# A change to a kernel

A Trainium2 kernel in raw Bass. Each change is traced through the code before it is run; then its result is given, and at the end why.

## The inputs

From the reference program:

~~~python
D_MODEL = 1024
BATCH = 1
SEQ = 512
DEPTH = 2
MEM_LEN = 256
EPS = 1e-6
SSM_HEADS = 16
SSM_HEAD_DIM = 64
D_SSM = SSM_HEADS * SSM_HEAD_DIM
SSM_GROUPS = 4
SSM_STATE = 128
SSM_CONV = 4
SSM_CHUNK = 128
CONV_CH = D_SSM + 2 * SSM_GROUPS * SSM_STATE
MLA_HEADS = 16
QK_NOPE = 64
QK_ROPE = 32
V_DIM = 64
Q_LORA = 384
KV_LORA = 256
D_ATTN = MLA_HEADS * V_DIM
ROPE_THETA = 10000.0
Q_BLOCK = 128
D_MIX = D_SSM + D_ATTN
_O1 = D_SSM
_O2 = _O1 + CONV_CH
_O3 = _O2 + SSM_HEADS
_O4 = _O3 + Q_LORA
_O5 = _O4 + KV_LORA
D_IN = _O5 + QK_ROPE
IN_SPLITS = (_O1, _O2, _O3, _O4, _O5)
MEM_HEADS = 4
MEM_HEAD_DIM = D_MODEL // MEM_HEADS
D_FF = 2816
FFN_CONV = 3
CTX_LEN = 256
GRID_W = 64
N_MIXERS = 3
HEAD_DIM = 64
N_HEADS = D_MODEL // HEAD_DIM
N_KV_HEADS = max(1, N_HEADS // 4)
NA_WIN_H = 8
NA_WIN_W = 16
NA_QCOLS = 16
NA_KCOLS = NA_QCOLS + NA_WIN_W
SWA_RADIUS = 128
D_FF_2 = ((8 * D_MODEL // 3 + 127) // 128) * 128
CONV_W = 3
RMS_EPS = 1e-6
NEG_INF = -1e30
def setup_inputs(seed=0):
    out = dict(first_inputs(seed))
    for name, value in second_inputs(seed + 1).items():
        if name != "x":
            out[name + "_2"] = value
    return out
def setup_inputs(seed=0):
    import zlib
    import numpy as np
    out = dict(_drawn_inputs(seed))
    spreads = {}
    factors = {'ssm_norm': 3.758,
     'q_norm': 4.401,
     'attn_out_norm': 3.351,
     'norm_mem_q': 8.0,
     'norm_mem_kv': 8.0,
     'norm_ffn': 3.464,
     'ffn_conv_b': 3.363,
     'g_attn_2': 8.0,
     'g_ffn_2': 6.501,
     'na_g_q_2': 8.0,
     'na_g_k_2': 8.0,
     'na_rpb_2': 6.698,
     'swa_g_q_2': 8.0,
     'swa_g_k_2': 8.0,
     'swa_sink_2': 8.0,
     'ffn_conv_b_2': 6.983}
    for name, (base, spread) in spreads.items():
        noise = np.random.default_rng([zlib.crc32(name.encode()), seed]).standard_normal(out[name].shape)
        drawn = base * np.exp(spread * noise) if base else spread * noise
        out[name] = jnp.asarray(drawn.astype(out[name].dtype))
    for name, factor in factors.items():
        out[name] = (out[name] * factor).astype(out[name].dtype)
    return out
~~~

## The kernel

This version passes the check below. Parts that the changes do not touch are left out, as marked.

~~~python
from contextlib import ExitStack
import numpy as np
import concourse.bass as bass
from concourse import mybir
F32 = mybir.dt.float32
F32R = mybir.dt.float32r
I32 = mybir.dt.int32
ALU = mybir.AluOpType
ACT = mybir.ActivationFunctionType
AX = mybir.AxisListType
P = 128
SEQ, CTX, DM = 512, 256, 1024
LAYERS = 2
KD = DM // P
QB = SEQ // P
# ... lines 16 to 20 left out
NOPE, ROPE, VD = 64, 32, 64
QL, KVL = 384 // P, 256 // P
MLA_HEADS, PAIRS = 16, 8
MEM = 256
MEM_HEADS = 4
FF = 2816 // P
FTAPS = 3
HEADS, HD, KV_HEADS = 16, 64, 4
# ... lines 29 to 69 left out
    at, tile, split, chunk = {}, 0, 0, 0
# ... lines 71 to 78 left out
def columns():
    at, n = {}, 0
    def add(name, k):
        nonlocal n
        at[name] = n
# ... lines 84 to 88 left out
                        ("a_log", 1), ("b_mod", 6 * KD), ("g_attn", KD), ("g_ffn", KD), ("gq", 1), ("gk", 1),
                        ("f2conv_w", FTAPS * 2 * FF), ("f2conv_b", 2 * FF)):
            add((name, l), k)
# ... lines 92 to 98 stand in the diff
FOLD_AT = SIN_AT + SEQ
SQUARE = 32
N_CONST = FOLD_AT + 2 * P - SQUARE
MLA_SCALE = (NOPE + ROPE) ** -0.5
def build(nc, a_stream, a_x, a_mem, a_ctx, a_pos, a_cols, a_const, a_bias, a_mod, a_out):
    L, n_tiles = place_linears()
    COL, n_cols = columns()
    with ExitStack() as stack:
# ... lines 107 to 110 left out
        def rounded(name, shape):
            return nc.alloc_sbuf_tensor_at(name + "_parts", shape, F32R, offset=place[name])
# ... lines 113 to 128 left out
        ARENA = 23040
        arena = sb("arena", [P, ARENA])
        assert all(place[name] % LINE == 0 for name in ("ring", "x", "h", "ctx", "hc", "sq", "conv", "rstd", "lines", "quarters", "arena"))
        const = sb("const", [P, N_CONST])
# ... lines 133 to 141 left out
        inv2 = sb("inv2", [P, 2, 2])
        raw2 = sb("raw2", [P, 2, 2])
        esink = sb("esink", [P, 2, 2])
        inv_row = sb("inv_row", [P, P])
# ... lines 146 to 150 left out
        inv_t = sb("inv_t", [P, 2, QB])
        decay_a = sb("decay_a", [16, 1])
        nsink = sb("nsink", [P, HEADS])
# ... lines 154 to 159 stand in the diff
            n = int(np.prod(shape))
            assert at + n <= ARENA
            v = of[:, at:at + n]
# ... lines 163 to 166 left out
            return cut(at, *shape, of=arena_parts)
        def K(name):
            return const[:, CONST_AT[name]:CONST_AT[name] + P]
# ... lines 170 to 175 stand in the diff
        small = cut(12288, SMALL, SEQ)
        qT = cut(15872, 4, SEQ)
        kT = cut(17920, 4, SEQ)
# ... lines 179 to 208 left out
        last512 = cut_parts(ARENA - SEQ, SEQ)
        rest_mix = [quarters_parts[:, k, :] for k in range(4)] + chunks_at(15872)[:4]
        rest_mq, rest_ffn, rest_ssm = chunks_at(0), chunks_at(FF * SEQ), chunks_at(4096)
        o_high, oc_high, z_high = cut_parts(0, KD, SEQ), cut_parts(16384, KD, CTX), cut_parts(8192, KD, SEQ)
        rest_na = [quarters_parts[:, k, :] for k in range(4)] + [lines_parts[:, k, :] for k in range(3)] + [last512]
        rest_na_ctx = [cut_parts(12288 + k * CTX, CTX) for k in range(KD)]
        rest_ctx = [lines_parts[:, k // 2, k % 2 * CTX:(k % 2 + 1) * CTX] for k in range(6)] + [last512[:, :CTX], last512[:, CTX:]]
# ... lines 216 to 220 left out
        v2_swa = cut(7168, 6, KV_HEADS * HD)
# ... lines 222 to 228 left out
        S = {}
        for name in ("mem_in", "pos_in", "cols_in", "const_in", "tables_in", "ctx_in", "stored", "tile_used", "lin_free",
                     "sq_ready", "sq_added", "norm_mm", "mixed", "squared_gain", "final_done", "turned_sum", "spread", "var_ready", "std_ready", "newton", "rstd_ready", "normed", "modded",
                     "conv_base", "conv_tap", "xbc_ready", "silu_ready", "glu_ready",
                     "h_half", "h_ready", "raw_half", "raw_used", "tile_half", "half_ready", "rest_ready", "gh_ready", "g_ready", "ang", "trig", "rope_done", "kpe_mul", "kpe_ready", "q_proj", "q_evac", "k_evac", "v_evac", "o_evac",
                     "mla_inv", "mla_pn", "sc_done", "biased", "max_raw", "nm_ready", "p_done", "ri_ready", "pn_done", "pt_done",
# ... lines 235 to 242 stand in the diff
        bias_in = [sem(f"bias_in{i}") for i in range(2)]
        mod_landed = [sem(f"mod_landed{i}") for i in range(MOD_TILES)]
        x_in = [sem(f"x_in{k}") for k in range(KD)]
        def wait(eng, name, value):
            if not isinstance(value, int) or value > 0:
                eng.wait_ge(S[name] if isinstance(name, str) else name, value)
# ... lines 249 to 259 left out
        class Norm:
            def __init__(self, n_chunks, width, features, exact=False, bank=4, pooled=False, tail=1, halves=True, turned=None, columns=1, slots=conv):
# ... lines 262 to 270 left out
                self.turned0 = sum(m.turned is not None for m in norms)
# ... lines 272 to 301 left out
        def pre_rest_dve(dve, pre, chunks):
            for k in chunks:
                dve.wait_ge(S["pre_high"], pre.at + k + 1)
                dve.scalar_tensor_tensor(out=pre.rest[k], in0=x[:, k, :], scalar=pre.gain_of(k), in1=pre.high[k].bitcast(F32),
                                         op0=ALU.mult, op1=ALU.subtract).then_inc(S["pre_rest"], 1)
# ... lines 307 to 334 left out
        def norm_pe(pe, nm, only=None):
# ... lines 336 to 442 left out
        def high_act(act, nm, high, shift=None, moved=None, chunks=None):
            for k in chunks or range(nm.n):
# ... lines 445 to 452 left out
                else:
                    act.activation(to, of_, ACT.Copy).then_inc(S["half_ready"], 1)
# ... lines 455 to 518 left out
        def highs(act, lin, then={}):
# ... lines 520 to 629 left out
        def linear_each(eng, lin, op, half=None, tail=False, head=1, ahead=0):
# ... lines 631 to 651 left out
        def rows_pe(pe, lin, lhs, n_tok, width, ready=lambda k: (), hook={}, after=None, bank=0):
            per = TILE // width
            for t in range(lin.tiles):
# ... lines 655 to 659 left out
                for kk in range(per):
# ... lines 661 to 663 left out
                    part = slice(kk * width, (kk + 1) * width)
# ... lines 665 to 680 left out
        def rows_act(act, lin, n_tok, width, dst, then={}, bank=0):
            per = KD * width // TILE
            for t in range(lin.tiles):
# ... lines 684 to 686 left out
                if t % per == per - 1:
                    act.wait_ge(S["tile_used"], lin.split0 + t + 1)
                    at = bank + t // per * n_tok
                    act.activation(dst(t // per), ps[:, at:at + n_tok, :width], ACT.Copy).then_inc(S["lin_free"], 1)
# ... lines 691 to 703 left out
        def heads_of(a):
            return slice(a * HD, (a + 1) * HD)
        def att_pe(pe, A, p, half, par, first, last, fill={}):
# ... lines 707 to 725 left out
            def values(un, u0, n):
# ... lines 727 to 729 left out
                blocks = un["w"] // P
# ... lines 731 to 756 left out
        def att_dve(dve, A, p, half, par, first, last, then={}):
            def top(un, u0, n):
# ... lines 759 to 763 left out
                for i, (lo, hi, add) in enumerate(un["add"]):
                    part = psf[:, A.scores[n % 2] + lo:A.scores[n % 2] + hi]
                    dve.tensor_tensor(part, part, add, ALU.add).then_inc(S["biased"], 1)
                if un["add"]:
                    dve.wait_ge(S["biased"], un["biased"])
                dve.tensor_reduce(nmax[:, c], sc, AX.X, ALU.max, negate=True).then_inc(S["nm_ready"], 1)
            def normalise(un, u0, n):
                c = slice(n % 4, n % 4 + 1)
                dve.wait_ge(S["p_done"], u0 + (n + 1))
                dve.reciprocal(inv_of[:, c], psum_of[:, c]).then_inc(S["ri_ready"], 1)
                dve.wait_ge(S["ri_ready"], un["pn"])
# ... lines 775 to 786 left out
        def att_act(act, A, p, half, par, first, last, then={}):
# ... lines 788 to 814 left out
        MLA_UNITS, MEM_UNITS, NA_UNITS, SWA_UNITS = 2 * QB, MEM_HEADS * QB, QB + CTX // P, QB
# ... lines 816 to 818 left out
        U_NA = LAYERS * per_layer
        U_SWA = U_NA + PAIRS * NA_UNITS
        B_MLA = [l * PAIRS * MLA_UNITS for l in range(LAYERS)]
        B_NA = LAYERS * PAIRS * MLA_UNITS
        B_SWA = B_NA + PAIRS * QB
        INV_NA = LAYERS * MEM_UNITS
        INV_SWA = INV_NA + PAIRS * NA_UNITS
# ... lines 826 to 849 left out
        def lat_high_act(act, l, k):
            if k == 0:
                act.wait_ge(S["normed"], N[l]["kv"].done)
                act.wait_ge(S["dt_d"], 15 * (l + 1))
            act.activation(lat_high[k], small[:, k, :], ACT.Copy).then_inc(S["lat_high"], 1)
        def mw_high_act(act, l, p, section):
# ... lines 856 to 863 left out
            act.activation(mw_high[section], ring[:, t % RING, slice(*SECTIONS[section])], ACT.Copy).then_inc(S["mw_high"], 1)
        def mla_rests_pool(pool, l, p):
            t = L["mla", l].tile0 + 2 * p
            for section in range(len(SECTIONS)):
# ... lines 868 to 870 left out
                pool.tensor_tensor(mw_rest[section], ring[:, t % RING, slice(*SECTIONS[section])], mw_high[section].bitcast(F32), ALU.subtract)                    .then_inc(S["raw_used" if section == 2 else "mw_rest"], 1)
# ... lines 872 to 918 left out
        def mla_pe(pe, l):
            units = mla_units(l)
            first = U_MLA[l]
            pe.wait_ge(S["normed"], N[l]["kv"].done)
# ... lines 923 to 981 left out
        def mla_dve(dve, l):
# ... lines 983 to 987 left out
            def top(un):
                dve.wait_ge(S["sc_done"], un.at + 1)
                edge = un.scores[:, un.b * P:un.w]
                dve.tensor_tensor(edge, edge, K("causal"), ALU.add).then_inc(S["biased"], 1)
                dve.wait_ge(S["biased"], un.biased)
# ... lines 993 to 1018 left out
        def mla_act(act, l):
            units = mla_units(l)
            lin = L["mla", l]
            def evac_k(p):
# ... lines 1023 to 1028 left out
                act.activation(kT[0:64, 2 * par + 1, :], ps[64:P, 0, :], ACT.Copy).then_inc(S["k_evac"], 1)
            def evac_v(p):
# ... lines 1031 to 1034 left out
                act.activation(vT[:, par * QB:(par + 1) * QB, :].rearrange("p b (t d) -> p b t d", t=3)[:, :, 0:3:2, :],
                               ps[:, 1, :].rearrange("p (b a d) -> p b a d", b=QB, a=2), ACT.Copy).then_inc(S["v_evac"], 1)
# ... lines 1037 to 1041 left out
            def copy(un):
# ... lines 1043 to 1045 left out
                act.activation(un.probT, un.turned, ACT.Copy).then_inc(S["pt_ready"], 1)
# ... lines 1047 to 1063 left out
        def mla_squares_pool(pool, nm, l):
# ... lines 1065 to 1074 left out
            for k in range(QL + KVL):
                pool.wait_ge(S["lat_high"], l * (QL + KVL) + k + 1)
                pool.tensor_tensor(lat_rest[k], small[:, k, :], lat_high[k].bitcast(F32), ALU.subtract).then_inc(S["lat_rest"], 1)
# ... lines 1078 to 1268 left out
        def ssd_dve(dve, l):
# ... lines 1270 to 1273 left out
            for j in range(KD):
                dve.wait_ge(S["xs_t"], l * KD + j + 1)
                dve.tensor_tensor(xd[:, :, j * P:(j + 1) * P].rearrange("p c (h d) -> p c h d", h=2),
                                  ps[:, j % 2, :].rearrange("p (c h d) -> p c h d", c=QB, h=2),
                                  tcol(0, CC, 2 * j, 2).unsqueeze(3).to_broadcast([P, QB, 2, 64]), ALU.mult).then_inc(S["xd_evac"], 1)
            for g in range(GROUPS):
                dve.wait_ge(S["cb_done"], l * GROUPS + g + 1)
                dve.tensor_tensor(cbm[:, g, :].rearrange("p (c n) -> p c n", c=QB), ps[:, 4 + g % 2, :].rearrange("p (c n) -> p c n", c=QB),
                                  K("lower").unsqueeze(1).to_broadcast([P, QB, P]), ALU.mult).then_inc(S["cb_evac"], 1)
            for g in range(GROUPS):
# ... lines 1284 to 1290 left out
                for c in (1, 2):
                    dve.wait_ge(S["prev_step"], p0 + 2 * c - 1)
                    end = c * P + P - 1
                    dve.tensor_tensor(prevs[:, c, :].rearrange("p (r d) -> p r d", r=4), prevs[:, c - 1, :].rearrange("p (r d) -> p r d", r=4),
                                      ecs[:, :, end:end + 1].to_broadcast([P, 4, 64]), ALU.mult).then_inc(S["prev_step"], 1)
# ... lines 1296 to 1345 left out
        at = 0
# ... lines 1347 to 1354 left out
        def taps_dve(dve, lin, base0, taps0, width, taps, then=None, half=None, head=1):
# ... lines 1356 to 1371 left out
        def up_act(act, lin, key_w, key_b, base_tap, pair0, width, down, then=None, head=1, pre=None):
# ... lines 1373 to 1418 left out
        D_AT, at = {}, 0
# ... lines 1420 to 1451 left out
        def g_high_act(act, key, pair0, width, n):
            if n < L[key].tiles:
# ... lines 1454 to 1457 left out
                act.activation(g_high[t][:, :, :width], glu[:, 2 * pair:2 * pair + 2, :width], ACT.Copy).then_inc(S["gh_ready"], 1)
        def split_input(eng, key, width, n):
            if n < L[key].tiles:
                pair, t = n % PAIRS_G, (L[key].tile0 + n) % 2
                eng.wait_ge(S["gh_ready"], D_AT[key] + n + 1)
                eng.tensor_tensor(g_rest[t][:, :, :width], glu[:, 2 * pair:2 * pair + 2, :width],
                                  g_high[t][:, :, :width].bitcast(F32), ALU.subtract).then_inc(S["g_ready"], 1)
        def down_act(act, key, pair0, width, then={}):
# ... lines 1466 to 1495 left out
        def down_pool(pool, key, then={}, inputs=None):
# ... lines 1497 to 1517 left out
        STEPS = 4 * MOD_TILES
# ... lines 1519 to 1525 left out
        def mod_tile_dve(dve, l, g, j):
            at = group_at(l, g)
            dve.wait_ge(mod_landed[j], at * 16 + 16)
            for kk in range(2):
                for v in range(2):
                    n, k = 4 * j + 2 * kk + v, 2 * j + kk
                    part, last = mod_tile[j][:, kk, :], n >= STEPS - 2
# ... lines 1533 to 1535 left out
                    if n < 2:
                        dve.tensor_scalar(mod_acc[v], part, cond[:, k, v:v + 1], None, ALU.mult).then_inc(S["mod_step"], 1)
# ... lines 1538 to 1545 left out
        def mod_fold_dve(dve, l, g):
            at = group_at(l, g)
            dve.wait_ge(S["mod_turned"], at + 1)
            wait(dve, "mod_ready", l)
            to = mod_sums[:, g, :] if isinstance(g, int) else mod_sums[:, bass.ds(g, 1), :].rearrange("p g n -> p (g n)")
            dve.tensor_reduce(to, mod_turned.rearrange("p (b n) -> p b n", n=SQUARE), AX.X, ALU.add).then_inc(S["mod_folded"], 1)
        def mod_sum_pe(pe, l):
            pe.wait_ge(S["mod_folded"], MOD_GROUPS * (l + 1))
            wait(pe, "mod_ready", l)
# ... lines 1555 to 1559 left out
        def mod_add_dve(dve, l):
            dve.wait_ge(S["mod_summed"], l + 1)
            bias = cols[:, COL["b_mod", l]:COL["b_mod", l] + 6 * KD].rearrange("p (g q) -> p g q", q=4)
            dve.tensor_tensor(mod[:, l, :, :].rearrange("p (g q) v -> p g q v", q=4), ps[:, 7, 0:2 * 4 * MOD_GROUPS].rearrange("p (g v q) -> p g q v", v=2, q=4),
                              bias.unsqueeze(3).to_broadcast([P, MOD_GROUPS, 4, 2]), ALU.add).then_inc(S["mod_ready"], 1)
        def mod_gain_dve(dve, l):
            dve.wait_ge(S["mod_ready"], l + 1)
            for w, (key, sc) in enumerate((("g_attn", SC1), ("g_ffn", SC2))):
                g = cols[:, COL[key, l]:COL[key, l] + KD].unsqueeze(2).to_broadcast([P, KD, 2])
                dve.scalar_tensor_tensor(out=gain[:, l, w, :, :], in0=mod[:, l, sc:sc + KD, :], scalar=1.0, in1=g, op0=ALU.add,
                                         op1=ALU.mult).then_inc(S["gain_ready"], 1)
            dve.wait_ge(S["gain_ready"], 2 * (l + 1))
# ... lines 1572 to 1605 left out
        def o_high_act(act, at, evac, value, to, of_):
            act.wait_ge(S[evac], value)
            act.activation(to, of_, ACT.Copy).then_inc(S["o_high"], 1)
        def o_rest_dve(dve, at, top, to, of_):
            dve.wait_ge(S["o_high"], at + 1)
            dve.tensor_tensor(to, of_, top.bitcast(F32), ALU.subtract).then_inc(S["o_rest"], 1)
        def out_tile(n):
            return n // 8 * 4 + n % 4, n % 8 >= 4
        def out_pe(pe, l, hook={}):
            lin = L["out", l]
            wait(pe, "lin_free", lin.chunk0)
            for n in range(lin.tiles):
# ... lines 1618 to 1622 left out
                for k in range(KD):
                    if n == 0:
                        pe.wait_ge(S["o_rest"], O_OUT[l] + k + 1)
# ... lines 1626 to 1638 left out
        def out_residual_dve(dve, l, to, then={}):
# ... lines 1640 to 1644 left out
                    dve.tensor_tensor(to[:, m, :], to[:, m, :], ps[:, m % 4, :], ALU.add).then_inc(S["lin_free"], 1)
# ... lines 1646 to 1661 left out
        def mem_dve(dve, l):
            def out(hd):
                at = 2 * (hd % 2)
                dve.wait_ge(S["mo_high"], l * MEM_HEADS + hd + 1)
                dve.tensor_tensor(h_parts[:, 2 * hd:2 * hd + 2, :], ps[:, at:at + 2, :], o_high[:, 2 * hd:2 * hd + 2, :].bitcast(F32),
                                  ALU.subtract).then_inc(S["mo_evac"], 1)
            att_dve(dve, mem_pass(l), 0, 0, 0, True, True, {QB * hd + 7: lambda hd=hd: out(hd) for hd in range(MEM_HEADS - 1)})
            out(MEM_HEADS - 1)
        def mem_act(act, l):
            def out(hd):
                act.wait_ge(S["pv_done"], U_MEM[l] + (hd + 1) * QB)
                at = 2 * (hd % 2)
                act.activation(o_high[:, 2 * hd:2 * hd + 2, :], ps[:, at:at + 2, :], ACT.Copy).then_inc(S["mo_high"], 1)
            att_act(act, mem_pass(l), 0, 0, 0, True, True, {QB * hd + 6: lambda hd=hd: out(hd) for hd in range(MEM_HEADS - 1)})
            out(MEM_HEADS - 1)
        N = []
# ... lines 1678 to 1695 left out
        QK_AT, at = {}, 0
# ... lines 1697 to 1700 left out
        def qk_pe(pe, key, rhs, width, ready=lambda k: (), also=None, after=None, midway=None, finish=True):
            q0 = QK_AT[key]
            def hook(i, j):
                m = i * 4 + j
                pe.wait_ge(S["qsq_ready"], q0 + m + 1)
                if not (isinstance(i, int) and q0 + m < 2):
                    pe.wait_ge(S["qstd_ready"], q0 + i * 4 + (j - 1))
                pe.matmul(ps[:, 4 + j % 2, :width], K("blocks"), sq[:, j, :width], start=True, stop=True).then_inc(S["qsq_mm"], 1)
# ... lines 1709 to 1712 left out
        def qk_act(act, key, width, scaled, behind_first=None):
            q0 = QK_AT[key]
            scale, bias = (1.0, "hd_eps") if scaled else (1.0 / HD, "eps")
            def op(i, j, m):
                if not (isinstance(i, int) and i == 0):
                    act.wait_ge(S["qsq_mm"], q0 + i * 4 + (j - 3))
                act.activation(sq[:, j, :width], ps[:, j, :width], ACT.Square).then_inc(S["qsq_ready"], 1)
                act.wait_ge(S["qsq_mm"], q0 + m + 1)
                if not (isinstance(i, int) and q0 + m < 2):
                    act.wait_ge(S["qrstd_ready"], q0 + i * 4 + (j - 1))
                act.activation(root_of[j % 2][:, :width], ps[:, 4 + j % 2, :width], ACT.Sqrt, bias=col(bias), scale=scale).then_inc(S["qstd_ready"], 1)
# ... lines 1724 to 1726 left out
        def qk_dve(dve, key, width, dst, gain_of, then=None, half=None):
            q0 = QK_AT[key]
            def op(i, j, m):
                dve.wait_ge(S["lin_free"], L[key].chunk0 + m)
                dve.wait_ge(S["qstd_ready"], q0 + m + 1)
                dve.reciprocal(rstd[:, :width], root_of[j % 2][:, :width]).then_inc(S["qrstd_ready"], 1)
                dve.wait_ge(S["qrstd_ready"], q0 + m + 1)
# ... lines 1734 to 1741 left out
        TURNED, VALUES, INVERSE = 5 * 512, 7 * 512, 4 * 512
        class Duo:
# ... lines 1744 to 1750 left out
            def block_done(self, n):
                un = self.units[n]
                return un.block if un.heads[-1] == 1 else None
            def scores(self, n):
                un, at = self.units[n], n % 2 * 1024
                return psf[:, at:at + un.step * len(un.heads)].rearrange("p (a k) -> p a k", a=len(un.heads))[:, :, 0:un.w]
            def turned(self, n):
                un = self.units[n]
                return psf[:, TURNED:TURNED + un.step * len(un.heads)].rearrange("p (a k) -> p a k", a=len(un.heads))[:, :, 0:un.w]
# ... lines 1760 to 1770 left out
        def duo_pe(pe, D):
            def scores(n):
                un = D.units[n]
                wait(pe, "p_done", D.u0 + n - 1)
                for lo, hi, key in un.of.k:
                    for i, a in enumerate(un.heads):
                        for at, end in ((lo, hi),) if hi <= 512 or lo >= 512 else ((lo, 512), (512, hi)):
                            mm = pe.matmul(D.scores(n)[:, i, at:end], un.of.q(heads_of(a)), k2[heads_of(a), un.of.kv, key + at - lo:key + end - lo],
                                           start=True, stop=True)
                mm.then_inc(S["sc_done"], 1)
            def turn(n):
                pe.wait_ge(S["p_done"], D.u0 + n + 1)
                wait(pe, "pt_ready", D.u0 + n)
                un = D.units[n]
                for i in range(len(un.heads)):
                    for b in range(un.w // P):
                        mm = pe.transpose(D.turned(n)[:, i, b * P:(b + 1) * P], D.cut(D.prob, n)[:, i, b * P:(b + 1) * P], ident)
                mm.then_inc(S["pt_done"], 1)
            def values(n):
                v = D.block_done(n)
# ... lines 1791 to 1801 stand in the diff
                pe.wait_ge(S["pt_ready"], D.u0 + n + 1)
                for b in range(block.w // P):
                    for a in range(2):
                        pT = D.cut(D.probT, n)[:, a, :] if block.w <= 512 else D.cut(D.probT, n - 1 + a)[:, 0, :]
                        mm = pe.matmul(psf[heads_of(a), VALUES:VALUES + P], block.v(b, a), pT[:, b * P:(b + 1) * P],
# ... lines 1807 to 1812 stand in the diff
            scores(1)
            for name, value in D.turn_ready:
                wait(pe, name, value)
            for n in range(N):
                if n >= 2:
                    values(n - 2)
                if n + 2 < N:
                    scores(n + 2)
                turn(n)
            values(N - 2)
            values(N - 1)
        def duo_exps_act(act, D, n):
            un = D.units[n]
            act.wait_ge(S["nm_ready"], D.u0 + n + 1)
            wait(act, "pt_done", D.u0 + n - 1)
            wait(act, "ri_ready", D.inv0 + un.block - 1)
            for i, a in enumerate(un.heads):
                ins = act.activation(D.cut(D.prob, n)[:, i, :], D.scores(n)[:, i, :], ACT.Exp, bias=top2[:, un.block % 2, a:a + 1],
                                     accum_out=sum2[:, un.block % 2, a:a + 1])
            ins.then_inc(S["p_done"], 1)
        def duo_copy_act(act, D, n):
            act.wait_ge(S["pt_done"], D.u0 + n + 1)
# ... lines 1835 to 1840 stand in the diff
            dve.tensor_copy(inv_row[:, :], psf[:, INVERSE:INVERSE + P]).then_inc(S["inv_row"], 1)
            dve.wait_ge(S["inv_row"], at)
            dve.wait_ge(S["pv_done"], D.v0 + v + 1)
            dve.tensor_tensor(block.to, block.view(psf[:, VALUES:VALUES + P]), block.view(inv_row[:, :]), ALU.mult).then_inc(S[D.evac], 1)
        def na_blocks():
            out = []
            for p in range(PAIRS):
                cols_of = lambda a, p=p: slice(p * P + a * HD, p * P + (a + 1) * HD)
# ... lines 1849 to 1869 left out
        NA = Duo(U_NA, INV_NA, na_blocks(), na_prob, na_probT, "na_evac", [("lin_free", L["v", 0].chunk0 + 1)],
                 [("lin_free", L["v", 0].freed)], {4: ("shifted", 4)})
        NA.v0 = U_NA
        def na_bias(pool, p):
            for a in range(2):
                pool.dma_start(bias_of[p % 2][:, a, :, :], a_bias[2 * p + a]).then_inc(bias_in[p % 2], 16)
        def na_pool(pool):
            pool.wait_ge(S["tile_used"], L["v", 0].split0 + L["v", 0].tiles)
            for half in range(2):
                pool.wait_ge(S["lin_free"], L["v", 0].chunk0 + half + 1)
                cs = slice(half * 512, half * 512 + 512)
                pool.tensor_copy(v2_shifted[0:64, :, cs], v2[64:P, 0:3, cs]).then_inc(S["shifted"], 1)
                pool.tensor_copy(v2_shifted[64:P, :, cs], v2[0:64, 1:4, cs]).then_inc(S["shifted"], 1)
            for p in range(2, PAIRS):
                pool.wait_ge(S["biased"], B_NA + (p - 1) * QB)
                na_bias(pool, p)
        def na_pe(pe):
            duo_pe(pe, NA)
        def na_dve(dve):
            added = [0]
            def top(n):
                un = NA.units[n]
                dve.wait_ge(S["sc_done"], U_NA + n + 1)
                for lo, hi, bias in un.of.add:
                    dve.wait_ge(bias_in[un.of.p % 2], 32 * (un.of.p // 2 + 1))
                    part = NA.scores(n)[:, :, lo:hi]
                    dve.tensor_tensor(part, part, bias, ALU.add).then_inc(S["biased"], 1)
                    added[0] += 1
                    dve.wait_ge(S["biased"], B_NA + added[0])
# ... lines 1899 to 1910 stand in the diff
                    duo_out_dve(dve, NA, n - 3)
                if 1 <= n <= N:
                    inverse(n - 1)
                p, at = divmod(n, NA_UNITS)
                if p and at in (4, 5) and n < N:
# ... lines 1916 to 1918 left out
        def na_act(act):
            def high_of_pair(p, context):
                to, of_ = (oc_high, hc) if context else (o_high, h)
                done = (4, 6) if p else (6, 4)
                o_high_act(act, O_NA + p * 2 + context, "na_evac", p * NA_UNITS + done[context], to[:, p, :], of_[:, p, :])
            N = len(NA.units)
            for n in range(N + 1):
                if n < N:
# ... lines 1927 to 1932 stand in the diff
                if n == N - 3:
                    first_high(act, L["o", 0])
            high_of_pair(PAIRS - 1, False)
            high_of_pair(PAIRS - 1, True)
        def na_ready(k):
            return [("o_rest", O_NA + 2 * k + 1)]
# ... lines 1939 to 1941 left out
        def rope2_pe(pe, m):
            pe.wait_ge(S["lin_free"], L["q", 1].chunk0 + m + 1 if m < KD else L["k", 1].chunk0 + m - KD + 1)
            wait(pe, "rot_sin", m - 1)
            pe.matmul(ps[:, 6 + m % 2, :], K("rot"), rope2_chunk(m), start=True, stop=True).then_inc(S["rot_mm"], 1)
        def rope2_dve(dve, m):
            dve.wait_ge(S["rot_mm"], m + 1)
            wait(dve, "roped", m - 3)
            dve.tensor_tensor(conv[:, m % 4, :], ps[:, 6 + m % 2, :], const[:, SIN_AT:SIN_AT + SEQ], ALU.mult).then_inc(S["rot_sin"], 1)
            dve.wait_ge(S["rot_sin"], m + 1)
            dve.wait_ge(S["rot_cos"], m + 1)
            dve.tensor_tensor(rope2_chunk(m), rope2_chunk(m), conv[:, m % 4, :], ALU.add).then_inc(S["roped"], 1)
        def rope2_pool(pool, m):
            pool.wait_ge(S["rot_mm"], m + 1)
            pool.tensor_tensor(rope2_chunk(m), rope2_chunk(m), const[:, COS_AT:COS_AT + SEQ], ALU.mult).then_inc(S["rot_cos"], 1)
        PER_CHUNK = ROT0 // KV_HEADS
        def swa_blocks():
            out = []
            for p in range(PAIRS):
                kv = p // 2
                for b in range(QB):
# ... lines 1962 to 1964 left out
                    if b > 0:
                        add.append((0, P, K("anti")))
                    if b < QB - 1:
                        add.append(((b + 1 - lo_b) * P, (b + 2 - lo_b) * P, K("causal")))
                    k = [(0, win + CTX, lo_b * P)] if hi_b == QB else [(0, win, lo_b * P), (win, win + CTX, SEQ)]
                    def values(kb, a, kv=kv, lo_b=lo_b, win=win):
                        return v2_swa[:, lo_b + kb if kb * P < win else QB + kb - win // P, kv * HD:(kv + 1) * HD]
# ... lines 1972 to 1974 left out
        SWA = Duo(U_SWA, INV_SWA, swa_blocks(), swa_prob, swa_probT, "swa_evac",
                  [("lin_free", L["vc", 1].freed), ("roped", ROT0)], [])
        SWA.v0 = U_SWA
        def swa_pe(pe):
            duo_pe(pe, SWA)
        def swa_dve(dve):
            added = [0]
            def top(n):
                un, c = SWA.units[n], SWA.units[n].c
                at, v = 2 * un.of.p, un.block % 2
                dve.wait_ge(S["sc_done"], U_SWA + n + 1)
                for lo, hi, mask in un.of.add:
                    part = SWA.scores(n)[:, :, lo:hi]
                    dve.tensor_tensor(part, part, mask.unsqueeze(1).to_broadcast([P, len(un.heads), P]), ALU.add).then_inc(S["biased"], 1)
                    added[0] += 1
                dve.wait_ge(S["biased"], B_SWA + added[0])
                dve.tensor_reduce(raw2[:, v, c], SWA.scores(n), AX.X, ALU.max, negate=True).then_inc(S["max_raw"], 1)
                dve.wait_ge(S["max_raw"], n + 1)
                dve.tensor_tensor(top2[:, v, c], raw2[:, v, c], nsink[:, at + c.start:at + c.stop], ALU.min).then_inc(S["nm_ready"], 1)
            def inverse(n):
                v = SWA.block_done(n)
                if v is None:
                    return
                dve.wait_ge(S["p_done"], U_SWA + n + 1)
# ... lines 1999 to 2004 stand in the diff
                if v is not None:
                    duo_out_dve(dve, SWA, v)
            def rest_of_pair(p):
# ... lines 2008 to 2013 stand in the diff
                    out(n - 3)
                if 1 <= n <= N:
# ... lines 2016 to 2019 left out
        def swa_act(act):
            def high_of_pair(p):
                o_high_act(act, O_SWA + p, "swa_evac", (p + 1) * SWA_UNITS, o_high[:, p, :], h[:, p, :])
            N, per = len(SWA.units), len(SWA.units) // PAIRS
            for n in range(N + 1):
                if n < N:
                    un = SWA.units[n]
                    duo_exps_act(act, SWA, n)
                    for a in un.heads:
                        ins = act.activation(esink[:, un.block % 2, a:a + 1], cols[:, COL["sink"] + 2 * un.of.p + a:COL["sink"] + 2 * un.of.p + a + 1],
                                             ACT.Exp, bias=top2[:, un.block % 2, a:a + 1])
# ... lines 2031 to 2036 stand in the diff
                    first_high(act, L["o", 1])
            high_of_pair(PAIRS - 1)
        def of(t, w=None):
            return (lambda k: t[:, k, :]) if w is None else (lambda k: t[:, k, 0:w])
# ... lines 2041 to 2061 left out
        def next_act(act, l):
            nm = N2[1]["a"]
            def then(i, j):
                c = i * 4 + j if isinstance(i, int) else None
                if c is None:
# ... lines 2067 to 2110 left out
        def _(pe):
# ... lines 2112 to 2152 left out
            for l in range(LAYERS):
# ... lines 2154 to 2176 left out
                else:
# ... lines 2178 to 2190 left out
                    linear_pe(pe, L["o", l], pair_of(of(o_high), HP), SEQ, lambda k: [("o_rest", O_SWA + k + 1)])
# ... lines 2192 to 2196 left out
        def _(dve):
            for l in range(LAYERS):
                n = N[l]
# ... lines 2200 to 2202 left out
                    pre_rest_dve(dve, PRE["small", l], range(4, KD))
                split_dve(dve, n["mix"], X, lambda k: col(("norm_mix", l), k), HP, rest_of(rest_mix))
                if l > 0:
# ... lines 2206 to 2211 stand in the diff
                norm_dve(dve, n["kv"], lambda k: small[:, QL + k, :], lambda k: col(("kv_norm", l), k), lambda k: small[:, QL + k, :])
                dt_dve(dve, l)
                mla_rope_dve(dve, l)
# ... lines 2215 to 2238 left out
                if l == LAYERS - 1:
                    dve.memset(pair_of_ones[:, :, 0:1], 1.0)
                    g = cols[:, COL["final_norm"]:COL["final_norm"] + KD].unsqueeze(2)
# ... lines 2242 to 2290 left out
        def _(act):
            act.dma_start(const[:, 0:2 * P], a_const[:, 0:2 * P]).then_inc(S["const_in"], 16)
# ... lines 2293 to 2295 left out
            act.dma_start(posi[:, :], a_pos.to_broadcast([P, SEQ])).then_inc(S["pos_in"], 16)
            def down_squares(nm, src, lin, at=12):
                return {at + k: lambda k=k: squares_act(act, nm, src, freed(lin), [k]) for k in range(4)}
            for l in range(LAYERS):
# ... lines 2300 to 2372 left out
                else:
                    def load_context():
                        act.wait_ge(S["mod_ready"], LAYERS)
# ... lines 2376 to 2442 left out
        def _(pool):
# ... lines 2444 to 2454 left out
            pool.dma_start(const[:, 2 * P:], a_const[:, 2 * P:]).then_inc(S["tables_in"], 16)
            for l in range(LAYERS):
# ... lines 2457 to 2472 left out
                if l < LAYERS - 1:
                    then[16] = lambda: squares_pool(pool, N[l + 1]["mix"])
# ... lines 2475 to 2483 left out
            heads_output(0, U_NA + PAIRS * NA_UNITS)
# ... lines 2485 to 2490 left out
                return lambda i, j: rope2_pool(pool, first + i * 4 + j - 2) if 0 <= first + i * 4 + j - 2 < ROT0 else None
            rests(pool, L["q", 1], rotate(0))
            rests(pool, L["k", 1], rotate(KD))
            rests(pool, L["kc", 1], rotate(ROT0))
            rests(pool, L["v", 1])
            rests(pool, L["vc", 1])
            heads_output(1, U_SWA + PAIRS * SWA_UNITS)
            up_pool(pool, L["up2", 1], PAIR0["up2", 1], SEQ, ("down2", 1))
            down_pool(pool, ("down2", 1))
def tiles_of(w):
    k, m = w.shape
# ... lines 2502 to 2514 left out
def pack_stream(a):
    plan, n_tiles = place_linears()
    out = np.zeros((n_tiles, P, TILE), np.float32)
    def put(key, tiles):
        assert len(tiles) == plan[key].tiles, key
        out[plan[key].tile0:plan[key].done] = tiles
    half, rot = ROPE // 2, np.r_[ROPE // 2:ROPE, 0:ROPE // 2]
    d_ssm = SSM_HEADS * SSM_DIM
    for l in range(LAYERS):
# ... lines 2524 to 2528 left out
        for at in (64, 96):
            a_blk[:, at:at + ROPE] = rope
            b_blk[:, at:at + ROPE] = rope[:, rot]
        put(("small", l), tiles_of(np.concatenate([w[:, o[2]:o[3]], w[:, o[3]:o[4]], a_blk, b_blk], 1)))
        put(("xbc", l), tiles_of(w[:, o[0]:o[1]]))
# ... lines 2534 to 2575 left out
def pack_columns(a):
    at, n = columns()
    out = np.zeros((P, n), np.float32)
    def put(key, v):
        v = np.asarray(v, np.float32).reshape(-1, P).T
        out[:, at[key]:at[key] + v.shape[1]] = v
    rows = np.arange(P)
    for l in range(LAYERS):
        for key, name in (("norm_mix", "norm_mix"), ("conv_w", "ssm_conv_w"), ("conv_b", "ssm_conv_b"), ("ssm_norm", "ssm_norm"),
# ... lines 2585 to 2587 left out
            put((key, l), a[name][l])
        put(("dskip", l), np.repeat(a["d_skip"][l], SSM_DIM))
        w, b = a["ffn_conv_w"][l], a["ffn_conv_b"][l]
        put(("fconv_w", l), interleave(w[:, :FF * P], w[:, FF * P:]))
        put(("fconv_b", l), interleave(b[:FF * P], b[FF * P:]))
        w, b = a["ffn_conv_w_2"][l], a["ffn_conv_b_2"][l]
        put(("f2conv_w", l), interleave(w[:, FF * P:], w[:, :FF * P]))
        put(("f2conv_b", l), interleave(b[FF * P:], b[:FF * P]))
        out[:SSM_HEADS, at["dt_bias", l]] = a["dt_bias"][l]
        out[:SSM_HEADS, at["a_log", l]] = a["a_log"][l]
        put(("gq", l), np.tile((a["na_g_q_2"] if l == 0 else a["swa_g_q_2"])[0], 2))
        put(("gk", l), np.tile((a["na_g_k_2"] if l == 0 else a["swa_g_k_2"])[0], 2))
    put("final_norm", a["final_norm"])
    out[:, at["eps"]], out[:, at["half_eps"]], out[:, at["hd_eps"]] = EPS, -0.5 * EPS, HD * EPS
# ... lines 2602 to 2610 left out
def pack_constants():
    out = np.zeros((P, N_CONST), np.float32)
    i, j = np.arange(P)[:, None], np.arange(P)[None, :]
    def put(name, v):
        out[:, CONST_AT[name]:CONST_AT[name] + P] = v
    put("ident", i == j)
    put("ones", 1.0)
    put("blocks", i // HD == j // HD)
    put("causal", np.where(j <= i, 0.0, NEG))
# ... lines 2620 to 2625 stand in the diff
    n_axis = HD // 4
    inv = (np.float32(THETA) ** (-np.arange(n_axis, dtype=np.float32) / np.float32(n_axis))).astype(np.float32)
    ang = np.concatenate([(t // GRID_W).astype(np.float32)[:, None] * inv, (t % GRID_W).astype(np.float32)[:, None] * inv], -1)
# ... lines 2629 to 2671 left out
~~~

## The check

Each version is built for the chip and then run in the instruction-level simulator with its race detector on. The run must end, and the outputs must be finite and agree with the reference within bounds. A version can fail by a data race, a semaphore race, a deadlock, NaN or inf, wrong values, a read of memory that it has not written, or a refusal by the build. The simulator fills memory that was never written with NaN and refuses most reads of bytes that still belong to an earlier tile.

## Change 1, to the kernel above

~~~diff
--- before.py
+++ after.py
@@ -92,7 +92,7 @@
     for name, k in (("final_norm", KD), ("sink", HEADS), ("cond", 2 * KD), ("eps", 1), ("half_eps", 1), ("hd_eps", 1), ("inv_freq", 1), ("q_sin", 1), ("k_sin", 1)):
         add(name, k)
     return at, n
-CONST_NAMES = ["ident", "ones", "blocks", "causal", "anti", "lower", "rot"]
+CONST_NAMES = ["ident", "ones", "blocks", "causal", "anti", "lower", "rot", "eye"]
 CONST_AT = {k: i * P for i, k in enumerate(CONST_NAMES)}
 COS_AT = len(CONST_NAMES) * P
 SIN_AT = COS_AT + SEQ
@@ -154,6 +154,7 @@
         h_parts, ctx_parts, hc_parts = rounded("h", [P, KD, SEQ]), rounded("ctx", [P, KD, CTX]), rounded("hc", [P, KD, CTX])
         quarters_parts, lines_parts = rounded("quarters", [P, 4, SEQ]), rounded("lines", [P, 5, SEQ])
         arena_parts, sq_parts, rstd_parts = rounded("arena", [P, ARENA]), rounded("sq", [P, 4, SEQ]), rounded("rstd", [P, SEQ])
+        const_parts = rounded("const", [P, N_CONST])
         ps = stack.enter_context(nc.psum_tensor("ps", [P, 8, 512], F32))
         psf = ps[:, :, :].rearrange("p b n -> p (b n)")
         def cut(at, *shape, of=arena):
@@ -170,6 +171,7 @@
         def col(key, i=0):
             return cols[:, bass.ds(COL[key] + i, 1)] if not isinstance(i, int) else cols[:, COL[key] + i:COL[key] + i + 1]
         ident, ones = K("ident"), K("ones")
+        eye_r = const_parts[:, CONST_AT["eye"]:CONST_AT["eye"] + P]
         xbc = cut(0, XBC, SEQ)
         z = cut(8192, KD, SEQ)
         w_high, w_rest = cut_parts(18432, 2, TILE), cut_parts(20480, 2, TILE)
@@ -235,8 +237,8 @@
                      "pt_ready", "pv_done", "dt_a", "dt_d", "tcol", "xs_t", "xd_evac", "xd2_ready", "b_t", "b_evac", "cb_done",
                      "cb_evac", "csb_done", "ecs_ready", "t_ready", "e_ready", "m_ready", "st_done", "prev_step",
                      "cs_ready", "y_done", "y_evac", "yz_ready", "cond_ready", "mod_step", "mod_turned", "mod_folded", "mod_summed",
-                     "mod_ready", "gain_ready", "qsq_ready", "qsq_mm", "qstd_ready", "qrstd_ready", "rot_mm",
-                     "rot_cos", "rot_sin", "roped", "shifted", "inv_spread", "inv_row", "sink_exp", "sum_ready", "mo_evac", "na_evac", "swa_evac", "o_high", "o_rest", "mo_high",
+                     "mod_ready", "gain_ready", "qsq_ready", "qsq_mm", "eye_ready", "qstd_ready", "qrstd_ready", "rot_mm",
+                     "rot_cos", "rot_sin", "roped", "shifted", "inv_high", "inv_rest", "inv_spread", "inv_row", "sink_exp", "sum_ready", "mo_evac", "na_evac", "swa_evac", "o_high", "o_rest", "mo_high",
                      "k_proj", "lat_high", "lat_rest", "mw_high", "mw_rest", "pre_high", "pre_rest", "pre_rows", "pre_scaled", "nsink_ready"):
             S[name] = sem(name)
         landed = [sem(f"landed{i}") for i in range(RING)]
@@ -1791,11 +1793,10 @@
                 if v is None:
                     return
                 block = D.blocks[v]
-                pe.wait_ge(S["ri_ready"], D.inv0 + v + 1)
+                pe.wait_ge(S["inv_rest"], D.inv0 - INV_NA + v + 1)
                 wait(pe, D.evac, v)
-                for a in range(2):
-                    mm = pe.matmul(psf[heads_of(a), INVERSE:INVERSE + P], inv2[:, v % 2, a:a + 1].to_broadcast([P, HD]), ident,
-                                   start=True, stop=True)
+                for part, half in enumerate((inv_high, inv_rest)):
+                    mm = pe.matmul(psf[:, INVERSE:INVERSE + P], half(v), eye_r, start=part == 0, stop=part == 1)
                 mm.then_inc(S["inv_spread"], 1)
                 if v in D.value_ready:
                     wait(pe, *D.value_ready[v])
@@ -1807,6 +1808,7 @@
                                        start=b == 0, stop=b == block.w // P - 1)
                 mm.then_inc(S["pv_done"], 1)
             N = len(D.units)
+            pe.wait_ge(S["eye_ready"], 1)
             for name, value in D.ready:
                 wait(pe, name, value)
             scores(0)
@@ -1835,6 +1837,23 @@
             if n >= len(D.probT):
                 wait(act, "pv_done", D.v0 + D.units[n - len(D.probT)].block + 1)
             act.activation(D.cut(D.probT, n), D.turned(n), ACT.Copy).then_inc(S["pt_ready"], 1)
+        inv_high, inv_rest = (lambda v, i=i: last512[:, (2 * i + v % 2) * P:(2 * i + v % 2 + 1) * P] for i in range(2))
+        def by_head(t):
+            return t.rearrange("p (a d) -> p a d", a=2)
+        def inverse_high_act(act, D, n):
+            v = D.block_done(n)
+            if v is None:
+                return
+            act.wait_ge(S["ri_ready"], D.inv0 + v + 1)
+            wait(act, "inv_spread", D.inv0 - INV_NA + v - 1)
+            act.activation(by_head(inv_high(v)), inv2[:, v % 2, :].unsqueeze(2).to_broadcast([P, 2, HD]), ACT.Copy).then_inc(S["inv_high"], 1)
+        def inverse_rest_dve(dve, D, n):
+            v = D.block_done(n)
+            if v is None:
+                return
+            dve.wait_ge(S["inv_high"], D.inv0 - INV_NA + v + 1)
+            dve.tensor_tensor(by_head(inv_rest(v)), inv2[:, v % 2, :].unsqueeze(2).to_broadcast([P, 2, HD]), by_head(inv_high(v)).bitcast(F32),
+                               ALU.subtract).then_inc(S["inv_rest"], 1)
         def duo_out_dve(dve, D, v):
             block, at = D.blocks[v], D.inv0 - INV_NA + v + 1
             dve.wait_ge(S["inv_spread"], at)
@@ -1899,12 +1918,15 @@
                 dve.tensor_reduce(top2[:, un.block % 2, un.c], NA.scores(n), AX.X, ALU.max, negate=True).then_inc(S["nm_ready"], 1)
             def inverse(v):
                 dve.wait_ge(S["p_done"], U_NA + v + 1)
+                wait(dve, "inv_rest", NA.inv0 - INV_NA + v - 1)
                 dve.reciprocal(inv2[:, v % 2, :], sum2[:, v % 2, :]).then_inc(S["ri_ready"], 1)
             def rest_of_pair(p, context):
                 top, of_, to = (oc_high, hc, hc_parts) if context else (o_high, h, h_parts)
                 o_rest_dve(dve, O_NA + p * 2 + context, top[:, p, :], to[:, p, :], of_[:, p, :])
             N = len(NA.units)
             for n in range(N + 3):
+                if 2 <= n < N + 2:
+                    inverse_rest_dve(dve, NA, n - 2)
                 if n < N:
                     top(n)
                 if n >= 3:
@@ -1927,6 +1949,7 @@
                     duo_exps_act(act, NA, n)
                 if n > 0:
                     duo_copy_act(act, NA, n - 1)
+                    inverse_high_act(act, NA, n - 1)
                 p, at = divmod(n, NA_UNITS)
                 if p and at in (3, 4) and n < N:
                     high_of_pair(p - 1, at == 4)
@@ -1999,6 +2022,7 @@
                 dve.wait_ge(S["sink_exp"], n + 1)
                 dve.tensor_tensor(sum2[:, v % 2, :], sum2[:, v % 2, :], esink[:, v % 2, :], ALU.add).then_inc(S["sum_ready"], 1)
                 dve.wait_ge(S["sum_ready"], v + 1)
+                wait(dve, "inv_rest", SWA.inv0 - INV_NA + v - 1)
                 dve.reciprocal(inv2[:, v % 2, :], sum2[:, v % 2, :]).then_inc(S["ri_ready"], 1)
             def out(n):
                 v = SWA.block_done(n)
@@ -2008,6 +2032,8 @@
                 o_rest_dve(dve, O_SWA + p, o_high[:, p, :], h_parts[:, p, :], h[:, p, :])
             N, per = len(SWA.units), len(SWA.units) // PAIRS
             for n in range(N + 3):
+                if 2 <= n < N + 2:
+                    inverse_rest_dve(dve, SWA, n - 2)
                 if n < N:
                     top(n)
                 if n >= 3:
@@ -2031,6 +2057,7 @@
                     ins.then_inc(S["sink_exp"], 1)
                 if n > 0:
                     duo_copy_act(act, SWA, n - 1)
+                    inverse_high_act(act, SWA, n - 1)
                 if n % per == 3 and n > per:
                     high_of_pair(n // per - 1)
                 if n == N - 3:
@@ -2206,6 +2233,7 @@
                     pre_scale_dve(dve, PRE["small", l], L["small", l], n["mix"], of(small), "lin_free")
                 if l == 0:
                     dve.wait_ge(S["tables_in"], 16)
+                    dve.tensor_copy(eye_r, K("eye")).then_inc(S["eye_ready"], 1)
                     rope_dve(dve)
                 taps_dve(dve, L["xbc", l], CB_FIRST[l], TAPS_AT["xbc", l], SEQ, conv_taps(l))
                 norm_dve(dve, n["q"], of(small), lambda k: col(("q_norm", l), k), of(small))
@@ -2620,6 +2648,7 @@
     put("anti", np.where(j >= i, 0.0, NEG))
     put("lower", i <= j)
     half = HD // 2
+    put("eye", i == j)
     put("rot", np.where((i // HD == j // HD) & (j % HD < half) & (i % HD == j % HD + half), -1.0, 0.0)
         + np.where((i // HD == j // HD) & (j % HD >= half) & (i % HD == j % HD - half), 1.0, 0.0))
     t = np.arange(SEQ)
~~~

### Trace

1. Hunks in order.
 - `CONST_NAMES` gains "eye": index 7, columns 896 to 1023; `COS_AT` becomes 1024, and `SIN_AT`, `FOLD_AT`, `N_CONST` move by 128.
 - `const_parts`: an F32R view of the const bytes. `eye_r`: its eye columns.
 - Semaphores `eye_ready`, `inv_high`, `inv_rest`.
 - `values` in `duo_pe`: two accumulating F32R matmuls into bank 4 replace two fp32 half-height ones; the wait moves from `ri_ready` to `inv_rest`.
 - `duo_pe` waits on `eye_ready`.
 - New helpers on ScalarE and VectorE, with four [P,128] slots in `last512`.
 - NA and SWA: a WAR wait before the reciprocal, a rest at the head of each DVE trip, a high after each ACT copy.
 - DVE copies eye at l == 0; `pack_constants` fills it.

2. Are the eye bytes right and present? Two DMAs fill const: ACT's `const[:, 0:2 * P]` and Pool's `const[:, 2 * P:]`, counted by `tables_in`. Columns 896 to 1023 belong to the second. The copy stands directly after `dve.wait_ge(S["tables_in"], 16)`. It reads and writes identical addresses, so each element only replaces itself; the shifted-overlap hazard of the two-port mode in the Trainium skill's VectorE page needs differing starts. 0 and 1 survive rounding. The copy increments `eye_ready` once, and `duo_pe` waits for 1 both times. All table columns derive from `CONST_AT` or `COS_AT`, and `put("eye", i == j)` uses the same map.

3. Growth is 128 fp32, or 512 bytes per partition. The full total is not printed, so no sum can be formed. `rounded("const", ...)` looks up `place["const"]`; `const = sb("const", ...)` precedes it, as with the other pairs, though the body of `sb` is left out.

4. Do the slots fit? `last512[:, (2 * i + v % 2) * P:...]`: i=0 gives 0:128 and 128:256; i=1 gives 256:384 and 384:512. The default `i=i` binds each index separately, and the generator unpacks to two lambdas. `last512` has 512 columns, arena 22528 to 23040.

5. Shapes and algebra. `inv2[:, v % 2, :]` is [P,2]; unsqueezed and broadcast it is [P,2,64], equal to `by_head` of a [P,128] slot. ACT writes F32R; DVE subtracts the slot bitcast to F32 and writes F32R in SBUF. The matmul gives out[m,q] = slot[q,m], so row a*64+d holds head a's inverse for query q. The old pair gave the same in `heads_of(a)`. High plus rest recovers nearly all the fp32 mantissa. Both operands are F32R, K=128, M=128, N=128.

6. PSUM flags: `start=part == 0` clears bank 4 over all four quadrants and the second matmul adds. VALUES is bank 7, TURNED starts at bank 5, scores take 0 to 3. Can the next start meet DVE's read of bank 4? `wait(pe, D.evac, v)` demands v outputs, and output v-1 follows its own `inv_row`. That orders the read before the write.

7. Slot reuse, block v=2, slot 0. ACT high(2) waits `ri_ready` INV_NA+3 and `inv_spread` 1. The spread count 1 means both matmuls of block 0 are done, the increment being on the second. DVE's read of high slot 0 by rest(0) must also be over: reciprocal(2) waits `inv_rest` 1, and `ri_ready` carries that to ACT. DVE rest(2) waits `inv_high` 3, which inherits the spread wait, so rest slot 0 is free of PE as well. `inv2` slot 0 is overwritten by reciprocal(2) after `inv_rest` 1, and rest(0) itself followed ACT's high(0). Both readers are covered.

8. Does rest(v) see reciprocal(v) on its own engine? A same-engine read needs a semaphore by the Trainium skill's DRAIN warning. The chain `ri_ready` to ACT, `inv_high` back to DVE supplies it.

9. NA trips for deadlock. N=48, one block per unit. Trip 2: PE wants values(0), hence rest(0). DVE begins trip 2 with rest(0), wanting high(0), from ACT trip 1 after copy(0). copy(0) needs turn(0), which PE issues in trip 0, before values(0). high(0) needs reciprocal(0), issued in DVE trip 1. ACT trip 1 also needs top(1), in DVE trip 1. It moves.

10. Middle trip n. DVE rest(n-2) needs ACT trip n-1, which needs turn(n-2) in PE trip n-2. That comes after values(n-4), needing rest(n-4) and out(n-5), both in DVE trip n-2 and earlier; and after scores(n), needing exps(n-2). Nothing points at DVE trip n. In PE trip n, values(n-2) needs out(n-3), in DVE trip n after rest(n-2) and top(n); top(n) needs scores(n), already issued. No cycle.

11. Last trips. DVE n=48: rest(46), out(45), reciprocal(47); n=49: rest(47), out(46); n=50: out(47). ACT n=48: copy(47), high(47). PE ends with values(46) and values(47), which need `na_evac` 47, given by out(46). The range `2 <= n < N + 2` covers 0 to 47 exactly.

12. Pair outputs inside these loops: ACT at n=9 waits `na_evac` 6, given by out(5) in DVE trip 8, whose rest(6) needs only ACT trip 7. DVE's o_rest at n=10 wants ACT trip 9, including high(8); its reciprocal(8) is DVE trip 9. Fine.

13. SWA: windows 512, 640, 640, 512 wide give 1+2+2+1 units per pair, 48 units, 32 blocks. `block_done` is None on first halves in every helper and in `values`, so counts agree. Base is INV_SWA-INV_NA=48. v=0 waits `inv_rest` 47: NA blocks 0 to 46, block 46 being the previous user of slot 0. ACT waits `inv_spread` 47 likewise. Reciprocal of a block waits `sink_exp` n+1, issued in ACT trip n, before high(n) in trip n+1. No loop arises.

14. Is `last512` free? It is also the eighth chunk of `rest_na` and the tail of `rest_ctx`. In NA, high(0) sits after copy(0), whose `pt_done` comes from turn(0), after PE's `lin_free` wait for `L["v", 0].freed`. In SWA, `L["vc", 1].freed` precedes scores(0). `w_rest` ends at 22528 and `oc_high` at 18432, so `first_high` does not touch it. Prob, probT, bias and shifted-v placements are left out, as are later layer-0 rests; an overlap there cannot be read. Later writers would generally follow `na_evac`, which implies the final spread.

15. Semaphore rules: `inv_high` is incremented by ACT only, `inv_rest` and `eye_ready` by DVE only, in order. No wait can be met by a different increment.

16. Weighing: ordering, shapes, flags and counts all close. The riskiest access is ACT's first write to `last512` over bytes the v linear reads; `[("lin_free", L["v", 0].freed)]` before turn(0) closes it. The unseen arena layout and SBUF total remain. The forecast is that the version passes.

Verdict before the run: it passes the check (chance of passing: 82 in 100).

### Result

The version passed the check. It also gave the right result on a Trainium2 chip.

## Why change 1 passed

A near version failed with a data race:

~~~text
RaceCondition: Serialization hazard (Pool instruction with Q7 core 0 reading SBUF partitions 64-79 then Pool instruction with Q7 core 4 reading SBUF partitions 64-79): the earlier instruction is Pool instruction #878 and engine Pool is only synchronized with Pool instructions through #875 when the current instruction issues; two Q7 cores both reading, or both writing, the same 16 SBUF partitions at the same time can corrupt data and hang the Pool engine (seen on trn2 hardware). Make the Pool engine wait for the earlier instruction's completion before it issues the current one.
Earlier instruction:
[cut]
~~~

From that version to this one (the hunks that bear on the fault; 3 others are left out):

~~~diff
--- before.py
+++ after.py
@@ -1848,7 +1848,10 @@
             wait(act, "inv_spread", D.inv0 - INV_NA + v - 1)
             act.activation(by_head(inv_high(v)), inv2[:, v % 2, :].unsqueeze(2).to_broadcast([P, 2, HD]), ACT.Copy).then_inc(S["inv_high"], 1)
-        def inverse_rest_pool(pool, D, v):
-            pool.wait_ge(S["inv_high"], D.inv0 - INV_NA + v + 1)
-            pool.tensor_tensor(by_head(inv_rest(v)), inv2[:, v % 2, :].unsqueeze(2).to_broadcast([P, 2, HD]), by_head(inv_high(v)).bitcast(F32),
+        def inverse_rest_dve(dve, D, n):
+            v = D.block_done(n)
+            if v is None:
+                return
+            dve.wait_ge(S["inv_high"], D.inv0 - INV_NA + v + 1)
+            dve.tensor_tensor(by_head(inv_rest(v)), inv2[:, v % 2, :].unsqueeze(2).to_broadcast([P, 2, HD]), by_head(inv_high(v)).bitcast(F32),
                                ALU.subtract).then_inc(S["inv_rest"], 1)
         def duo_out_dve(dve, D, v):
@@ -1897,10 +1900,7 @@
                 pool.tensor_copy(v2_shifted[0:64, :, cs], v2[64:P, 0:3, cs]).then_inc(S["shifted"], 1)
                 pool.tensor_copy(v2_shifted[64:P, :, cs], v2[0:64, 1:4, cs]).then_inc(S["shifted"], 1)
-            for p in range(PAIRS):
-                for v in range(p * NA_UNITS, (p + 1) * NA_UNITS):
-                    inverse_rest_pool(pool, NA, v)
-                if p + 2 < PAIRS:
-                    pool.wait_ge(S["biased"], B_NA + (p + 1) * QB)
-                    na_bias(pool, p + 2)
+            for p in range(2, PAIRS):
+                pool.wait_ge(S["biased"], B_NA + (p - 1) * QB)
+                na_bias(pool, p)
         def na_pe(pe):
             duo_pe(pe, NA)
~~~

The subtraction that forms `inv_rest` is the place that could most easily have broken, through the engine it runs on. Here `inverse_rest_dve` issues it on VectorE, behind `dve.wait_ge(S["inv_high"], D.inv0 - INV_NA + v + 1)`, and its `inv_rest` increment releases both the matmuls and the next reciprocal of that slot.

The near version issued the same `tensor_tensor` on Pool. `na_pool` precedes it with shifted copies such as `pool.tensor_copy(v2_shifted[64:P, :, cs], v2[0:64, 1:4, cs])`, whose operands start at different partitions. By the message's rule, two Q7 cores may not read the same 16 partitions at once. Cores are counted from an operand's start: a read from `v2[64:P, 0:3, cs]` gives partitions 64-79 to core 0, and a full-height read gives them to core 4. That matches the message. Instruction #878 is therefore likely one of the copies from `v2[64:P, ...]`, and the later one likely the first `inverse_rest_pool`. Its only wait was on `inv_high`, an ACT count, and the message says Pool was synchronized with itself only through #875.

In the passing version those copies are followed in `na_pool` by `pool.wait_ge(S["biased"], B_NA + (p - 1) * QB)` and DMAs, with no full-height Pool compute there. The ring of waits in steps 7 and 9 to 11 keeps slots and progress right.

The trace in hindsight. The forecast was right. Steps 7 to 11 decided it: slot reuse and progress close on `inv_rest`, `inv_spread` and `ri_ready`, and the recounted NA trips (48 units, rests 0 to 47) hold. Step 13's 6 units per pair, 48 units and 32 blocks also recount, as does `inv_rest` 47 covering blocks 0 to 46. Step 14 rested partly on left-out arena placements and the guess "would generally follow"; step 3 left the SBUF total open. The passed check, build and simulator run together, settles both for this build, and the chip run gave the right result. The trace never weighed which engine does the subtraction, the point on which the near version failed; since no Pool compute was added, no step needed it.

To carry over. When an elementwise step is placed on Pool after Pool copies whose operands start at another partition, count which Q7 core reads and which writes each 16 partitions in both instructions and look for a Pool wait or an explicit drain that covers the earlier one's completion.
